# RG-LRU block reshuffle: separate completion semaphores for the x_r and z_r store DMAs, with matching waits on ScalarE and VectorE

A Trainium2 kernel in raw Bass, reviewed for correctness before it was run.

## The reference

~~~python
import math
import jax, jax.numpy as jnp
from jax import lax
import numpy as np
D_MODEL = 4096
BATCH = 1
SEQ = 256
DEPTH = 1
CHUNK = 64
Q_BLOCK = 128
HEAD_DIM = 128
ATTN_WIDTH = D_MODEL // 2
ATTN_HEADS = ATTN_WIDTH // HEAD_DIM
RNN_WIDTH = D_MODEL // 2
RNN_BLOCKS = 16
RNN_BLOCK_DIM = RNN_WIDTH // RNN_BLOCKS
CONV_W = 4
RG_C = 8.0
N_BRANCH = 2
EPS = 1e-6
IN_SPLITS = (ATTN_WIDTH, ATTN_WIDTH, ATTN_WIDTH, ATTN_WIDTH, ATTN_HEADS, RNN_WIDTH, RNN_WIDTH)
IN_COLS = sum(IN_SPLITS)
kernel_name = "hybrid_fox_rglru_gated_merge"
def _rms(xf, eps=EPS):
    return xf * lax.rsqrt(jnp.mean(jnp.square(xf), axis=-1, keepdims=True) + eps)
def _split_cols(p):
    idx = np.cumsum(IN_SPLITS)[:-1].tolist()
    return jnp.split(p, idx, axis=-1)
def _forgetting_attention(q, k, v, log_f):
    B, H, S, Dh = q.shape
    n_blocks = S // Q_BLOCK
    scale = 1.0 / math.sqrt(Dh)
    F = jnp.cumsum(log_f, axis=-1)
    k_pos = jnp.arange(S)
    def block(i):
        start = i * Q_BLOCK
        q_blk = lax.dynamic_slice_in_dim(q, start, Q_BLOCK, axis=2)
        F_q = lax.dynamic_slice_in_dim(F, start, Q_BLOCK, axis=2)
        s = jnp.einsum('bhqd,bhkd->bhqk', q_blk, k) * scale
        s = s + (F_q[..., :, None] - F[..., None, :])
        q_pos = start + jnp.arange(Q_BLOCK)
        mask = q_pos[:, None] >= k_pos[None, :]
        s = jnp.where(mask, s, jnp.float32(-1e30))
        p = jax.nn.softmax(s, axis=-1)
        return jnp.einsum('bhqk,bhkd->bhqd', p, v)
    out = lax.map(block, jnp.arange(n_blocks))
    out = jnp.transpose(out, (1, 2, 0, 3, 4)).reshape(B, H, S, Dh)
    return out
def _causal_depthwise_conv(x, w, b):
    S = x.shape[1]
    xp = jnp.pad(x, ((0, 0), (CONV_W - 1, 0), (0, 0)))
    out = b
    for tap in range(CONV_W):
        out = out + xp[:, tap:tap + S, :] * w[tap]
    return out
def _rg_lru(xr, w_rg_a, b_rg_a, w_rg_x, b_rg_x, lru_lambda):
    B, S, W = xr.shape
    xb = xr.reshape(B, S, RNN_BLOCKS, RNN_BLOCK_DIM)
    r = jax.nn.sigmoid(jnp.einsum('bsnd,nde->bsne', xb, w_rg_a).reshape(B, S, W) + b_rg_a)
    i = jax.nn.sigmoid(jnp.einsum('bsnd,nde->bsne', xb, w_rg_x).reshape(B, S, W) + b_rg_x)
    log_a = -RG_C * r * jax.nn.softplus(-lru_lambda)
    a = jnp.exp(log_a)
    mult = jnp.sqrt(-jnp.expm1(2.0 * log_a))
    bx = mult * (i * xr)
    def combine(left, right):
        a_l, b_l = left
        a_r, b_r = right
        return a_l * a_r, a_r * b_l + b_r
    _, h = lax.associative_scan(combine, (a, bx), axis=1)
    return h
def setup_inputs(seed: int = 0) -> dict:
    key = jax.random.key(seed)
    ks = jax.random.split(key, 24)
    D = D_MODEL
    f32 = jnp.float32
    nrm = lambda k, shape, s: jax.random.normal(k, shape, f32) * s
    x = nrm(ks[0], (BATCH, SEQ, D), 1.0)
    c = nrm(ks[1], (BATCH, D), 1.0)
    w_ada = nrm(ks[2], (D, 3 * D), 0.5 * D ** -0.5)
    b_ada = nrm(ks[3], (3 * D,), 0.02)
    norm_w = 1.0 + nrm(ks[4], (D,), 0.02)
    w_in = nrm(ks[5], (D, IN_COLS), D ** -0.5)
    b_f = 3.0 + nrm(ks[6], (ATTN_HEADS,), 0.5)
    q_norm_w = 1.0 + nrm(ks[7], (HEAD_DIM,), 0.02)
    k_norm_w = 1.0 + nrm(ks[8], (HEAD_DIM,), 0.02)
    conv_w = nrm(ks[9], (CONV_W, RNN_WIDTH), CONV_W ** -0.5)
    conv_b = nrm(ks[10], (RNN_WIDTH,), 0.02)
    w_rg_a = nrm(ks[11], (RNN_BLOCKS, RNN_BLOCK_DIM, RNN_BLOCK_DIM), RNN_BLOCK_DIM ** -0.5)
    b_rg_a = nrm(ks[12], (RNN_WIDTH,), 0.02)
    w_rg_x = nrm(ks[13], (RNN_BLOCKS, RNN_BLOCK_DIM, RNN_BLOCK_DIM), RNN_BLOCK_DIM ** -0.5)
    b_rg_x = nrm(ks[14], (RNN_WIDTH,), 0.02)
    a_base = jax.random.uniform(ks[15], (RNN_WIDTH,), f32, 0.9, 0.999)
    sig_l = a_base ** (1.0 / RG_C)
    lru_lambda = jnp.log(sig_l) - jnp.log1p(-sig_l)
    w_br_attn = nrm(ks[16], (ATTN_WIDTH, D), ATTN_WIDTH ** -0.5)
    w_br_rnn = nrm(ks[17], (RNN_WIDTH, D), RNN_WIDTH ** -0.5)
    w_gate = nrm(ks[18], (D, N_BRANCH * D), D ** -0.5)
    b_gate = nrm(ks[19], (N_BRANCH * D,), 0.02)
    w_out = nrm(ks[20], (D, D), D ** -0.5)
    return {"x": x, "c": c, "w_ada": w_ada, "b_ada": b_ada, "norm_w": norm_w,
            "w_in": w_in, "b_f": b_f, "q_norm_w": q_norm_w, "k_norm_w": k_norm_w,
            "conv_w": conv_w, "conv_b": conv_b, "w_rg_a": w_rg_a, "b_rg_a": b_rg_a,
            "w_rg_x": w_rg_x, "b_rg_x": b_rg_x, "lru_lambda": lru_lambda,
            "w_br_attn": w_br_attn, "w_br_rnn": w_br_rnn, "w_gate": w_gate,
            "b_gate": b_gate, "w_out": w_out}
def reference(x, c, w_ada, b_ada, norm_w, w_in, b_f, q_norm_w, k_norm_w, conv_w, conv_b,
              w_rg_a, b_rg_a, w_rg_x, b_rg_x, lru_lambda, w_br_attn, w_br_rnn, w_gate,
              b_gate, w_out):
    dt = x.dtype
    f32 = jnp.float32
    B, S, D = x.shape
    mod = jnp.dot(jax.nn.silu(c.astype(f32)), w_ada.astype(f32)) + b_ada.astype(f32)
    shift, scale, gate_res = jnp.split(mod, 3, axis=-1)
    for _layer in range(DEPTH):
        h = _rms(x.astype(f32)) * norm_w.astype(f32)
        h = (h * (1.0 + scale[:, None, :]) + shift[:, None, :]).astype(dt)
        proj = jnp.einsum('bsd,de->bse', h, w_in)
        q, k, v, z_a, f_logit, x_r, z_r = _split_cols(proj)
        def heads(t):
            return t.reshape(B, S, ATTN_HEADS, HEAD_DIM).transpose(0, 2, 1, 3).astype(f32)
        qh = _rms(heads(q)) * q_norm_w.astype(f32)
        kh = _rms(heads(k)) * k_norm_w.astype(f32)
        vh = heads(v)
        log_f = jax.nn.log_sigmoid(f_logit.astype(f32) + b_f.astype(f32))
        log_f = jnp.transpose(log_f, (0, 2, 1))
        att = _forgetting_attention(qh, kh, vh, log_f)
        att = att.transpose(0, 2, 1, 3).reshape(B, S, ATTN_WIDTH)
        y_a = (att * jax.nn.silu(z_a.astype(f32))).astype(dt)
        y_a = jnp.einsum('bsw,wd->bsd', y_a, w_br_attn)
        xc = _causal_depthwise_conv(x_r.astype(f32), conv_w.astype(f32), conv_b.astype(f32))
        hr = _rg_lru(xc, w_rg_a.astype(f32), b_rg_a.astype(f32), w_rg_x.astype(f32),
                     b_rg_x.astype(f32), lru_lambda.astype(f32))
        y_r = (hr * jax.nn.silu(z_r.astype(f32))).astype(dt)
        y_r = jnp.einsum('bsw,wd->bsd', y_r, w_br_rnn)
        g = jax.nn.sigmoid(jnp.einsum('bsd,de->bse', h, w_gate).astype(f32) + b_gate.astype(f32))
        g_a, g_r = jnp.split(g, N_BRANCH, axis=-1)
        merged = (g_a * y_a.astype(f32) + g_r * y_r.astype(f32)).astype(dt)
        out = jnp.einsum('bsd,de->bse', merged, w_out)
        x = (x.astype(f32) + gate_res[:, None, :] * out.astype(f32)).astype(dt)
    return x
_drawn_inputs = setup_inputs
def setup_inputs(seed=0):
    import zlib
    import numpy as np
    out = dict(_drawn_inputs(seed))
    spreads = {}
    factors = {'b_ada': 3.884,
     'norm_w': 8.0,
     'b_f': 6.715,
     'q_norm_w': 8.0,
     'k_norm_w': 8.0,
     'conv_b': 6.569,
     'w_rg_a': 2.871,
     'b_rg_a': 64.0,
     'b_rg_x': 41.322,
     'b_gate': 21.846}
    for name, (base, spread) in spreads.items():
        noise = np.random.default_rng([zlib.crc32(name.encode()), seed]).standard_normal(out[name].shape)
        drawn = base * np.exp(spread * noise) if base else spread * noise
        out[name] = __import__('jax').numpy.asarray(drawn.astype(out[name].dtype))
    for name, factor in factors.items():
        out[name] = (out[name] * factor).astype(out[name].dtype)
    return out
~~~

## The kernel before

This version passed the check below.

Parts that the change does not touch are left out, as marked.

~~~python
from contextlib import ExitStack
import concourse.bass as bass
from concourse import mybir
F32 = mybir.dt.float32
F32R = mybir.dt.float32r
ALU = mybir.AluOpType
ACT = mybir.ActivationFunctionType
AX = mybir.AxisListType
P = 128
D = 4096
SEQ = 256
NT = SEQ // P
KT = D // P
HEADS = 16
WIDTH = HEADS * P
BLOCKS = WIDTH // P
TAPS = 4
EPS = 1e-6
CW = 512
UK = 2
BPJ = CW // P
LAND = 4
PARTS = 2
ACCS = 2
CH = D // CW
GU = D // (UK * P)
RU = WIDTH // (UK * P)
XR_COL = 4 * WIDTH + HEADS
K_BLK, V_BLK, ZA_BLK, XR_BLK, ZR_BLK = 16, 32, 48, 64, 80
SINGLES = 6
SIZES = [1] * SINGLES + [2] * ((D // (UK * P) - SINGLES) // 2)
GROUPS = len(SIZES)
FROM_UNIT = [sum(SIZES[:g]) for g in range(GROUPS + 1)]
GROUP_OF = [g for g, size in enumerate(SIZES) for _ in range(size)]
ADA_T = D // P
CHANNELS = UK * P
FIRST_TILES = ADA_T // 2
TILE_AT = [FIRST_TILES * (k - 1) for k in FROM_UNIT]
TILES = TILE_AT[GROUPS]
FIRST_ACC = 6, 7
BY_PE, JOINED = 3, 12
WARM = 28
RING = 3
EARLY_SLOT = 0, 1, 2, 8, 9, 10, 11, 12, 13, 14
EARLY = len(EARLY_SLOT)
LAST_REST = 4
ADA_PACE = (4, 5), (10, 11)
TURN_AT, SCALE_AT, LOW_AT, READY = (0, 3, 4), (0, 5, 5), (0, 6, 7), (0, 7, 9)
LOG1P_TERMS = 7
RES_TILES = ADA_T
RES_SLOTS = 4
# ... lines 52 to 60 left out
FIRST_DONE = first_rows(ADA_T) + 1
ADA_DONE = []
for i in range(TILES):
    ADA_DONE.append((ADA_DONE[-1] if i else FIRST_DONE) + 2 // SIZES[tile_group(i)])
RING_COUNT = []
# ... lines 66 to 98 left out
PLAN = wave_plan()
ENDING = [j for j, _, k1 in PLAN if k1 == GU]
KINDS = [("za", ZA_BLK, 3 * WIDTH), ("q", 0, 0), ("k", K_BLK, WIDTH), ("v", V_BLK, 2 * WIDTH),
         ("zr", ZR_BLK, XR_COL + WIDTH), ("xr", XR_BLK, XR_COL)]
COLUMNS = {}
for place, job in enumerate(ENDING):
    kind, blk0, col0 = KINDS[place // 4]
    COLUMNS[job] = (kind, place % 4, blk0 + place % 4 * BPJ, col0 + place % 4 * CW)
JOBS = []
UNITS = []
# ... lines 109 to 114 left out
N_A = len(UNITS)
# ... lines 116 to 118 left out
N_R = len(UNITS)
# ... lines 120 to 122 left out
N_O = len(UNITS)
add_job("out", 0, GU, 0)
JOINT = (CH - 2) // 2
PATTERN = "SOOOOSOSOSOSOSOO"
SEVEN = [2 * i for i in range(PATTERN.count("S"))]
EIGHT = [p for p in range(GU) if p not in SEVEN]
JOINT_AT, SEVEN_AT = [], []
# ... lines 130 to 139 left out
N_END = len(UNITS)
add_job("out", CH - 1, GU, 0)
N_ALL = len(UNITS)
SEVENS = len(SEVEN)
COMB_AT = {N_O + 6 + 2 * i if i < 4 else N_O + GU + 2 + 4 * (i - 4): i for i in range(SEVENS)}
X_AT = [N_R + 24, N_R + 48]
def side(n):
    return (n - JOBS[UNITS[n][0]][2]) % 2
N_W_JOBS = len(PLAN)
def last_unit(j):
    return JOBS[j][2] + JOBS[j][3] - 1
THIRD_END = group_last(GROUPS - 1)
ACC_OF, PRIOR = [], []
for j, (kind, index, u0, units, _) in enumerate(JOBS):
    free = [a for a in range(ACCS + 1) if a < ACCS or kind == "w" and u0 + units <= THIRD_END]
    users = {a: max((i for i in range(j) if ACC_OF[i] == a), default=-1) for a in free}
    ACC_OF.append(min(free, key=lambda a: (users[a], a)))
    PRIOR.append(users[ACC_OF[j]])
FIRST_OUT = next(j for j in range(len(JOBS)) if JOBS[j][0] == "out")
LEFT_ACC, RIGHT_ACC = 1 - ACC_OF[FIRST_OUT], ACC_OF[FIRST_OUT]
for j in range(FIRST_OUT + 1, len(JOBS)):
    ACC_OF[j] = LEFT_ACC
LAST_THIRD = max(j for j in range(len(JOBS)) if ACC_OF[j] == ACCS)
# ... lines 163 to 167 left out
SEEDED = [j for j in range(len(JOBS)) if seeded(j)]
FREED = []
# ... lines 170 to 179 left out
FINAL = {}
for j, (kind, index, *_) in enumerate(JOBS):
    if kind == "w" and index[2]:
        FINAL[COLUMNS[index[0]][:2]] = j
# ... lines 184 to 186 left out
EMPTY_AT, SILU_AT = {}, {}
# ... lines 188 to 192 left out
N_F = group_at(GROUPS - 1, READY) + 1
STATS_AT, n_stats, stat_u = {}, 0, 0
for what, blk0 in (("q", 0), ("k", K_BLK)):
    for i in range(4):
        stat_u = max(stat_u, last_unit(FINAL[what, i]) + 3)
        for b in range(BPJ):
            for t in range(NT):
                if len(STATS_AT.get(stat_u, [])) == 3:
                    stat_u += 1
                STATS_AT.setdefault(stat_u, []).append((FINAL[what, i], blk0 + i * BPJ + b, t))
N_RQK = stat_u + 1
N_HEAD = max(N_RQK + 4, last_unit(FINAL["v", 3]) + 3, N_A - 39)
HEAD_STEPS = ("turn", "score", "probs", "value", "y")
PE_ORDER = ("score", "value", "y", "probs", "turn")
ACT_ORDER = ("turn", "probs", "score", "y")
DVE_ORDER = ("score", "probs", "value", "y")
HEADS_AT = {}
for h in range(HEADS):
    for i, step in enumerate(HEAD_STEPS):
        HEADS_AT.setdefault(N_HEAD + (h + i) * 5 // 2, {})[step] = h
N_HEADS_END = max(HEADS_AT)
FROW_AT = {}
# ... lines 215 to 217 left out
RG_EVERY = 10
RSUM_AT = [N_R + (q + 1) * 2 * (GU + RU) for q in range(CH // 2)]
RG_START = [max(N_HEADS_END + 3, N_A + 11) + RG_EVERY * n for n in range(BLOCKS)]
assert RG_START[-1] + RG_EVERY + 10 <= N_R + 5
MT_AT = {N_O - RU + 1 + 2 * k: k for k in range(CH)}
RES_AT = {}
# ... lines 224 to 241 left out
def build(nc, x, c, w_ada, b_ada, norm_w, w_in, b_f, q_norm_w, k_norm_w, conv_w, conv_b,
# ... lines 243 to 245 left out
    with ctx:
# ... lines 247 to 254 left out
        def psum(name, shape):
            return ctx.enter_context(nc.psum_tensor(name, shape, F32))
        def sem(name):
            return ctx.enter_context(nc.semaphore(name))
        K = 1024
# ... lines 260 to 266 left out
        wide = lambda g: [P, 2, SIZES[g] * CHANNELS]
        acc_first = [at(f"acc_first{r}", wide(0), F32, r_hi + u * 2 * K) for r, u in enumerate(FIRST_ACC)]
        acc = [None] + [at(f"acc{g}", wide(g), F32, sums_at(g)) for g in range(1, GROUPS)]
        acc_lo = [None] + [at(f"acc_lo{g}", wide(g), F32R, sums_at(g)) for g in range(1, GROUPS)]
# ... lines 271 to 277 left out
        ya_lo = at("ya_lo", [P, HEADS, NT, P], F32R, blk(K_BLK))
        yr_hi = at("yr_hi", [P, BLOCKS, NT, P], F32R, blk(XR_BLK))
        yr_lo = at("yr_lo", [P, BLOCKS, NT, P], F32R, blk(ZR_BLK))
        merged = at("merged", [P, CH, NT, CW], F32, blk(V_BLK))
        xz = at("xz", [P, 2, BPJ, 2, NT, 32], F32, blk(V_BLK + 28))
        res_gate = at("res_gate", [P, CH, CW], F32, blk(0))
        res_land = at("res_land", [P, RES_SLOTS, 2 * CW], F32, blk(K_BLK))
# ... lines 285 to 368 left out
        accs = [ps_acc[:, 0], ps_acc[:, 1], ps_t[:].rearrange("p a b c d -> p a (b c d)")]
        turned_bank = lambda i: ps_acc[:, i // NT % ACCS, i % NT].rearrange("p (k t d) -> p k t d", k=2, t=NT)
        first_columns = lambda s, kk: (ps_c, ps_d)[kk][:, s * P:(s + 1) * P]
        landed = [sem(f"landed{i}") for i in range(LAND)]
        ada_first_in = [sem(f"ada_first_in{i}") for i in range(FIRST_TILES)]
        ada_last_in = sem("ada_last_in")
        ada_in = [sem(f"ada_in{i}") for i in range(RING)]
        hi_rdy, hi_used = sem("hi_rdy"), sem("hi_used")
        split_done, unit_done = sem("split_done"), sem("unit_done")
        acc_free, acc_copied = sem("acc_free"), sem("acc_copied")
        ada_used, dve_step = sem("ada_used"), sem("dve_step")
        c_in, small_in, bf_in = sem("c_in"), sem("small_in"), sem("bf_in")
        x_in = [sem(f"x_in{t}") for t in range(NT)]
        silu_c = sem("silu_c")
        consts, cols_t, cols_rdy = sem("consts"), sem("cols_t"), sem("cols_rdy")
        c_sig, ss_rdy, ms_rdy, rt_rdy, rstd_rdy = (sem("c_sig"), sem("ss_rdy"), sem("ms_rdy"),
                                                   sem("rt_rdy"), sem("rstd_rdy"))
        xs_rdy, xt_t, xt_rdy = sem("xs_rdy"), sem("xt_t"), sem("xt_rdy")
        seeded = sem("seeded")
        colsum, mod_rdy, h_rnd, h_rdy = sem("colsum"), sem("mod_rdy"), sem("h_rnd"), sem("h_rdy")
        sums_hi, sums_lo, modc_rdy = sem("sums_hi"), sem("sums_lo"), sem("modc_rdy")
        first_modc, first_rnd = sem("first_modc"), sem("first_rnd")
        sp_in, sp_e = sem("sp_in"), sem("sp_e")
        wf_in, wf_hi, wf_rdy, f_done, f_shift = (sem("wf_in"), sem("wf_hi"), sem("wf_rdy"),
                                                      sem("f_done"), sem("f_shift"))
        lf_in, lf_e, f_sum, f_kept = sem("lf_in"), sem("lf_e"), sem("f_sum"), sem("f_kept")
        f_zero, f_turned, f_cols, f_row_in, masked = (sem("f_zero"), sem("f_turned"), sem("f_cols"),
                                                      [sem(f"f_row_in{i}") for i in range(2)], sem("masked"))
        stat, stat_ms, stat_sq = sem("stat"), sem("stat_ms"), sem("stat_sq")
        z_sum, z_sig = sem("z_sum"), sem("z_sig")
        qn_rdy, fh_rdy, turned, qkt_rdy = sem("qn_rdy"), sem("fh_rdy"), sem("turned"), sem("qkt_rdy")
        scored, mx_rdy, pr_rdy, pr_t, prt_rdy = (sem("scored"), sem("mx_rdy"), sem("pr_rdy"),
                                                 sem("pr_t"), sem("prt_rdy"))
        valued, rden_rdy, y_rdy, y_t, ya_h, ya_rdy = (sem("valued"), sem("rden_rdy"), sem("y_rdy"), sem("y_t"), sem("ya_h"),
                                            sem("ya_rdy"))
        bias_in, gate_rdy, gate_used = sem("bias_in"), sem("gate_rdy"), sem("gate_used")
        wrg_in, xz_t, xz_in, tap0, xc_rdy, rg_done = (sem("wrg_in"), sem("xz_t"), sem("xz_in"), sem("tap0"), sem("xc_rdy"),
                                               sem("rg_done"))
        wrg_h, wrg_split, xc_h, xc_split = sem("wrg_h"), sem("wrg_split"), sem("xc_h"), sem("xc_split")
        ri_rdy, m2_rdy, mult_rdy, hh_rdy, yr_h, yr_rdy = (sem("ri_rdy"), sem("m2_rdy"),
                                                          sem("mult_rdy"), sem("hh_rdy"),
                                                          sem("yr_h"), sem("yr_rdy"))
        res_in = [sem(f"res_in{i}") for i in range(RES_SLOTS)]
        res_used, racc_h, racc_rdy, ones_rdy = (sem("res_used"), sem("racc_h"), sem("racc_rdy"),
                                                sem("ones_rdy"))
        rsum, rg_rdy, rbias_in = sem("rsum"), sem("rg_rdy"), sem("rbias_in")
        merged_rdy, mt_t, mt_h, mt_rdy = sem("merged_rdy"), sem("mt_t"), sem("mt_h"), sem("mt_rdy")
        y_x, x_last_in = sem("y_x"), sem("x_last_in")
        ot_rdy, out_rdy = sem("ot_rdy"), sem("out_rdy")
        four_in = [sem(f"four_in{i}") for i in range(2)]
        comb_in, comb_rdy, comb_h, comb_l = sem("comb_in"), sem("comb_rdy"), sem("comb_h"), sem("comb_l")
        tsum_rdy, seven_hi, seven_lo, seven_done = (sem("tsum_rdy"), sem("seven_hi"), sem("seven_lo"),
                                                    sem("seven_done"))
        first_kept, mixed_free, plain_kept, joined = (sem("first_kept"), sem("mixed_free"), sem("plain_kept"),
                                                      sem("joined"))
        stored, added = sem("stored"), sem("added")
        freed_sem = {"act": acc_copied, "dve": acc_free}
        rows = lambda w: w.rearrange("(k p) n -> p k n", p=P)
        w_in_v, w_gate_v, w_out_v = rows(w_in), rows(w_gate), rows(w_out)
        w_ba_v, w_br_v = rows(w_br_attn), rows(w_br_rnn)
        ada_v = w_ada.rearrange("(p t) (s n) -> p t s n", t=ADA_T, s=3)
        x_v = x.rearrange("b (t p) n -> p (b t) n", p=P)
        y_v = y.rearrange("b (t p) n -> p (b t) n", p=P)
        def weights(n):
            j, k = UNITS[n]
            kind, index = JOBS[j][:2]
            src, col = {"w": (w_in_v, 0), "ga": (w_gate_v, 0), "gr": (w_gate_v, D), "ba": (w_ba_v, 0),
                        "br": (w_br_v, 0), "out": (w_out_v, 0), "pair": (w_out_v, 0)}[kind]
            if kind == "pair":
                col = (1 + 2 * index + side(n)) * CW
            else:
                col += COLUMNS[index[0]][3] if kind == "w" else index * CW
            return src[:, k * UK:(k + 1) * UK, col:col + CW]
        mt_ps = ps_t[:].rearrange("p a b c d -> p (a b) c d")
        f_dram = nc.dram_tensor("f_dram", (HEADS, SEQ), F32).ap()
        block = ctx.enter_context(nc.Block())
        @block.gpsimd
        def _(pool):
            pool.memset(ident[:], 0.0).then_inc(consts, 1)
            pool.memset(mask[:], 0.0).then_inc(consts, 1)
            pool.memset(ones[:], 1.0).then_inc(consts, 1)
            pool.wait_ge(consts, 3)
            pool.affine_select(out=ident[:], in_=ident[:], compare_op=ALU.not_equal, fill=1.0,
                               base=0, pattern=[[-1, P]], channel_multiplier=1).then_inc(consts, 1)
            pool.affine_select(out=mask[:], in_=mask[:], compare_op=ALU.is_ge, fill=-1e30,
                               base=0, pattern=[[-1, P]], channel_multiplier=1).then_inc(consts, 1)
            pool.wait_ge(ada_used, group_done(GROUPS - 1))
            pool.memset(wf_parts[:, :, 1].bitcast(F32), 0.0).then_inc(f_zero, 1)
            pool.wait_ge(f_cols, 1)
            for h in range(HEADS):
                pool.wait_ge(f_row_in[h % 2], h // 2 * 16 + 16)
                if h:
                    pool.wait_ge(masked, h)
                pool.tensor_scalar(f_diff[:, 0], f_row[:, h % 2, 0:P], f_col[:, 0, h:h + 1], None, ALU.subtract
                                   ).then_inc(fh_rdy, 1)
                pool.tensor_scalar(f_diff[:, 1:3].rearrange("p a s -> p (a s)"), f_row[:, h % 2], f_col[:, 1, h:h + 1],
                                   None, ALU.subtract).then_inc(fh_rdy, 1)
                pool.wait_ge(fh_rdy, h * 3 + 2)
                pool.tensor_tensor(f_diff[:, 0:3:2], f_diff[:, 0:3:2], mask[:].unsqueeze(1).to_broadcast([P, 2, P]),
                                   ALU.subtract).then_inc(fh_rdy, 1)
            for n in range(BLOCKS):
                pool.wait_ge(xz_t, 2 * n + 2)
                for i in range(BPJ):
                    for jj in range(BPJ):
                        for s, b0 in enumerate((XR_BLK, ZR_BLK)):
                            pool.dma_start(store[32 * jj:32 * jj + 32, b0 + n, :, 32 * i:32 * i + 32],
                                           xz[32 * i:32 * i + 32, n % 2, jj, s]).then_inc(xz_in, 16)
            pool.wait_ge(y_x, 16 * len(X_AT))
            pool.wait_ge(out_rdy, 1)
            pool.dma_start(y_v[:, :, 0:CW], plain[:, 2:4], accum_op=ALU.add).then_inc(added, 16)
            for q in range(JOINT):
                pool.wait_ge(out_rdy, q + 2)
                for i in range(2):
                    cc = 2 * q + 1 + i
                    pool.dma_start(y_v[:, :, cc * CW:(cc + 1) * CW], whole[:, 2 * i:2 * i + 2], accum_op=ALU.add
                                   ).then_inc(added, 16)
        @block.sync
        def _(sp_):
            def load(n):
                if n >= LAND:
                    sp_.wait_ge(split_done, n - LAND + 1)
                sp_.dma_start(land[:, n % LAND], weights(n)).then_inc(landed[n % LAND], 16)
            def load_first(a):
                for r in range(2):
                    sp_.dma_start(ada_first[:, a, r], ada_v[:, 2 * a + r, 0:2, 0:CHANNELS]).then_inc(
                        ada_last_in if (a, r) == (FIRST_TILES - 1, 1) else ada_first_in[a], 16)
            def load_ada(i):
                g = tile_group(i)
                rows, c0, c1 = 2 // SIZES[g], FROM_UNIT[g] * CHANNELS, FROM_UNIT[g + 1] * CHANNELS
                if i < EARLY:
                    slot = EARLY_SLOT[i]
                    sp_.wait_ge(ada_used, first_rows(2 * slot + 2))
                    dst, landed_sem = ada_first[:, slot].rearrange("p t s n -> p (t s n)"), ada_first_in[slot]
                else:
                    b = i - EARLY
                    if b >= RING:
                        sp_.wait_ge(ada_used, ADA_DONE[i - RING])
                    if i == TILE_AT[GROUPS - 1]:
                        sp_.wait_ge(colsum, GROUPS)
                    dst, landed_sem = ada_ring[:, b % RING].rearrange("p a n -> p (a n)"), ada_in[b % RING]
                dst = dst.rearrange("p (t s n) -> p t s n", t=rows, s=2)
                for r in range(rows):
                    sp_.dma_start(dst[:, r], ada_v[:, (i - TILE_AT[g]) * rows + r, 0:2, c0:c1]).then_inc(landed_sem, 16)
            def load_four(s):
                if s >= 2:
# ... lines 514 to 516 left out
                q, p = s // SEVENS, SEVEN[s % SEVENS]
                for i, kk in enumerate((1, 0)):
                    sp_.dma_start(four[:, s % 2, 2 * i:2 * i + 2].rearrange("p a n -> p (a n)"),
                                  w_out_v[:, p * UK + kk, (1 + 2 * q) * CW:(3 + 2 * q) * CW]
# ... lines 521 to 530 left out
            for n in range(N_ALL):
# ... lines 532 to 546 left out
                for b in range(BLOCKS):
                    if n == RG_START[b] + 6:
                        if b == 0:
                            sp_.wait_ge(scored, HEADS)
                        else:
                            sp_.wait_ge(wrg_split, b)
                        sp_.dma_start(wrg[:, 0], w_rg_a[b]).then_inc(wrg_in, 16)
                        sp_.dma_start(wrg[:, 1], w_rg_x[b]).then_inc(wrg_in, 16)
                if N_A <= n < N_O:
                    g, u = divmod(n - N_A, GU + RU)
# ... lines 557 to 594 left out
        def _(act):
# ... lines 596 to 611 left out
            def mod_tiles(g):
                act.wait_ge(modc_rdy, g)
                if g == 1:
                    act.wait_ge(xt_rdy, KT // 2)
                for kk, k in enumerate(range(KT)[blocks(g)]):
                    part = xt[:, k].rearrange("p t d -> p (t d)")
                    act.activation(part, part, ACT.Identity, bias=modc[:, 0, kk:kk + 1], scale=modc[:, 1, kk:kk + 1]
# ... lines 619 to 653 left out
                for b in range(4):
                    take_xt(i * 4 + b)
            hi(0)
            act.wait_ge(first_modc, UK)
            for k in range(1, UK):
                round_first(k)
            hi(1)
            def head_step(step, h):
                if step == "turn":
                    act.wait_ge(turned, h + 1)
                    if h:
                        act.wait_ge(scored, h)
                    act.activation(qkt[:, 0], tq[:, 0:2].rearrange("p a b -> p (a b)"), ACT.Copy,
                                   scale=cols[:, 98:99]).then_inc(qkt_rdy, 1)
                    act.activation(qkt[:, 1], tq[:, 2:4].rearrange("p a b -> p (a b)"), ACT.Copy
                                   ).then_inc(qkt_rdy, 1)
                if step == "score":
                    act.wait_ge(mx_rdy, 2 * h + 2)
                    if h:
                        act.wait_ge(pr_t, h)
                    act.activation(pr[:, 0], ps_s[:, 0], ACT.Exp, bias=mx[:, 0:1],
                                   accum_out=den[:, h % 2, 0:1]).then_inc(pr_rdy, 1)
                    act.activation(pr[:, 1:3], ps_s[:, 1:3], ACT.Exp, bias=mx[:, 1:2],
                                   accum_out=den[:, h % 2, 1:2]).then_inc(pr_rdy, 1)
                if step == "probs":
                    act.wait_ge(pr_t, h + 1)
                    if h:
                        act.wait_ge(valued, h)
                    act.activation(prt[:], ps_p, ACT.Copy).then_inc(prt_rdy, 1)
                if step == "y":
                    act.wait_ge(y_t, h + 1)
                    if h < HEADS - 1:
                        act.wait_ge(y_rdy, 2 * h + 4)
                    act.activation(ya_hi[:, h], ps_y, ACT.Copy).then_inc(ya_h, 1)
            def rg_step(off, n):
                if off == 6:
                    act.wait_ge(xz_in, (n + 1) * 32 * BPJ * BPJ)
                    if n:
                        act.wait_ge(hh_rdy, n)
                    act.activation(xc[:], seq(XR_BLK + n), ACT.Identity,
                                   bias=prm[:, 64 + n:65 + n], scale=prm[:, 48 + n:49 + n]).then_inc(tap0, 1)
                if off == 7:
                    act.wait_ge(wrg_in, n * 32 + 32)
                    if n:
                        act.wait_ge(ri_rdy, n * 4)
                    act.activation(wrg_hi[:], wrg[:], ACT.Copy).then_inc(wrg_h, 1)
                if off == 8:
                    act.wait_ge(xc_rdy, n + 1)
                    act.activation(xc_hi[:], xc[:], ACT.Copy).then_inc(xc_h, 1)
                if off == RG_EVERY + 2:
                    act.wait_ge(rg_done, n + 1)
                    act.activation(ri[:, 0], ps_g[:, 0], ACT.Sigmoid, bias=prm[:, 80 + n:81 + n]
                                   ).then_inc(ri_rdy, 1)
                    act.activation(ri[:, 1], ps_g[:, 1], ACT.Sigmoid, bias=prm[:, 96 + n:97 + n]
                                   ).then_inc(ri_rdy, 1)
                    act.wait_ge(ri_rdy, n * 4 + 1)
                    act.activation(th[:], ri[:, 0], ACT.Tanh, scale=sp[:, 0, n:n + 1]).then_inc(ri_rdy, 1)
                if off == RG_EVERY + 3:
                    act.activation(av[:], ri[:, 0], ACT.Exp, scale=sp[:, 1, n:n + 1]).then_inc(ri_rdy, 1)
                if off == RG_EVERY + 5:
                    act.wait_ge(m2_rdy, n + 1)
                    act.activation(bx[:], bx[:], ACT.Sqrt, scale=2.0).then_inc(mult_rdy, 1)
                if off == RG_EVERY + 7:
                    act.wait_ge(hh_rdy, n + 1)
                    act.activation(yr_hi[:, n].rearrange("p t d -> p (t d)"), hh[:], ACT.Copy).then_inc(yr_h, 1)
            def mt_round(k):
                act.wait_ge(mt_t, k + 1)
                act.activation(h_hi[:, k * BPJ:(k + 1) * BPJ], mt_ps, ACT.Copy).then_inc(mt_h, 1)
            def seed(j):
                index = JOBS[j][1]
                prior = FREED[[i for i in range(j) if JOBS[i][0] == "w" and JOBS[i][1][0] == index[0]][-1]]
                act.wait_ge(freed_sem[prior[0]], prior[1])
                emptied = FREED[PRIOR[j]]
                act.wait_ge(freed_sem[emptied[0]], emptied[1])
                b0 = COLUMNS[index[0]][2]
                act.activation(accs[ACC_OF[j]].rearrange("p t (b d) -> p t b d", d=P),
                               store[:, b0:b0 + BPJ].rearrange("p b t d -> p t b d"), ACT.Copy).then_inc(seeded, 1)
            def keep_tiles(i):
                act.wait_ge(mt_t, i + 1)
# ... lines 733 to 768 left out
            for n in range(PARTS, N_ALL):
# ... lines 770 to 787 left out
                if n - PARTS == last_unit(j) and FREED[j][0] == "act":
                    act.wait_ge(unit_done, n - PARTS + 1)
                    b0 = COLUMNS[JOBS[j][1][0]][2]
                    act.activation(store[:, b0:b0 + BPJ].rearrange("p b t d -> p t b d"),
                                   accs[ACC_OF[j]].rearrange("p t (b d) -> p t b d", d=P), ACT.Copy
                                   ).then_inc(acc_copied, 1)
# ... lines 794 to 823 left out
                if n - 1 in EMPTY_AT:
                    for j in EMPTY_AT[n - 1]:
                        if is_silu(j):
                            n_silu += 1
                            act.wait_ge(z_sum, n_silu)
                            b0 = COLUMNS[JOBS[j][1][0]][2]
                            act.activation(store[:, b0:b0 + BPJ].rearrange("p b t d -> p t b d"),
                                           accs[ACC_OF[j]].rearrange("p t (b d) -> p t b d", d=P),
                                           ACT.Sigmoid).then_inc(z_sig, 1)
# ... lines 833 to 853 left out
        def _(dve):
# ... lines 855 to 897 left out
            def mod_columns(g, k0, k1, sums, *signal):
# ... lines 899 to 901 left out
                if g:
                    if SIZES[g] == 1:
                        st.did(dve.transpose(acc[g][:].rearrange("p s n -> p (s n)"), ps_c[:]))
                    else:
                        for i, rows in enumerate((ps_c, ps_d)):
                            st.did(dve.transpose(acc[g][:, i], rows[:]))
                    st.sync()
# ... lines 909 to 1013 left out
            def empty(j):
# ... lines 1015 to 1017 left out
                if kind == "w":
                    b0 = COLUMNS[index[0]][2]
                    part = store[:, b0:b0 + BPJ]
                    view = sums.rearrange("p t (b d) -> p b t d", d=P)
                    jobs = [i for i in range(j) if JOBS[i][0] == "w" and JOBS[i][1][0] == index[0]]
# ... lines 1023 to 1101 left out
            def silu_mul(j):
                b0 = COLUMNS[JOBS[j][1][0]][2]
                part = store[:, b0:b0 + BPJ]
                dve.tensor_tensor(part, accs[ACC_OF[j]].rearrange("p t (b d) -> p b t d", d=P), part,
                                  ALU.mult).then_inc(acc_free, 1)
# ... lines 1107 to 1138 left out
            def head_pre(h):
                if h:
                    dve.wait_ge(turned, h)
                qk = store[:, 0:2 * HEADS].rearrange("p (s b) t d -> p s b t d", s=2)
                r = rqk[:].rearrange("p (s b) t -> p s b t", s=2)
                for s in range(2):
                    dve.tensor_tensor(qn[:, s], qk[:, s, h], r[:, s, h].unsqueeze(2).to_broadcast([P, NT, P]),
                                      ALU.mult).then_inc(qn_rdy, 1)
            def head_step(step, h):
                if step == "score":
                    dve.wait_ge(scored, h + 1)
                    dve.wait_ge(fh_rdy, h * 3 + 3)
                    st.did(dve.tensor_tensor(ps_s, ps_s, f_diff[:], ALU.subtract), masked, h + 1)
                    st.sync()
                    if h:
                        dve.wait_ge(pr_rdy, h * 2)
                    dve.tensor_reduce(mx[:, 0:1], ps_s[:, 0], AX.X, ALU.max, negate=True).then_inc(mx_rdy, 1)
                    dve.tensor_reduce(mx[:, 1:2], ps_s[:, 1:3], AX.XY, ALU.max, negate=True).then_inc(mx_rdy, 1)
                if step == "probs":
                    dve.wait_ge(pr_rdy, 2 * h + 2)
                    dve.reciprocal(rden[:, h % 2], den[:, h % 2]).then_inc(rden_rdy, 1)
                if step == "value":
                    dve.wait_ge(rden_rdy, h + 1)
                    dve.wait_ge(valued, h + 1)
                    if h:
                        dve.wait_ge(y_t, h)
                    for t in range(NT):
                        dve.scalar_tensor_tensor(yt[:, t], ps_o[:, t], rden[:, h % 2, t:t + 1], store[:, ZA_BLK + h, t],
                                                 ALU.mult, ALU.mult).then_inc(y_rdy, 1)
                if step == "y":
                    dve.wait_ge(ya_h, h + 1)
                    dve.tensor_tensor(ya_lo[:, h], ps_y, ya_hi[:, h].bitcast(F32), ALU.subtract
                                      ).then_inc(ya_rdy, 1)
            def rg_step(off, n):
                if off == 0:
                    if n >= 2:
                        dve.wait_ge(xz_in, (n - 1) * 32 * BPJ * BPJ)
                    for s, b in enumerate((XR_BLK, ZR_BLK)):
                        dve.transpose(xz[:, n % 2, :, s].rearrange("p j t b -> p t j b"),
                                      store[:, b + n].rearrange("p t (j a) -> p t j a", j=BPJ)).then_inc(xz_t, 1)
                if off == 7:
                    dve.wait_ge(tap0, n + 1)
                    for back in range(1, TAPS):
                        tap = n + 16 * (TAPS - 1 - back)
                        st.did(dve.scalar_tensor_tensor(
                            xc[:, back:], seq(XR_BLK + n)[:, :SEQ - back],
                            prm[:, tap:tap + 1], xc[:, back:], ALU.mult, ALU.add),
                            *((xc_rdy, n + 1) if back == TAPS - 1 else ()))
                        st.sync()
                if off == 8:
                    dve.wait_ge(wrg_h, n + 1)
                    dve.tensor_tensor(wrg_lo[:], wrg[:], wrg_hi[:].bitcast(F32), ALU.subtract).then_inc(wrg_split, 1)
                if off == 9:
                    dve.wait_ge(xc_h, n + 1)
                    dve.tensor_tensor(xc_lo[:], xc[:], xc_hi[:].bitcast(F32), ALU.subtract).then_inc(xc_split, 1)
                if off == RG_EVERY + 2:
                    dve.wait_ge(ri_rdy, n * 4 + 3)
                    st.did(dve.tensor_scalar(bx[:], th[:], 1.0, None, ALU.add))
                    st.sync()
                    st.did(dve.reciprocal(bx[:], bx[:]))
                if off == RG_EVERY + 3:
                    st.sync()
                    dve.scalar_tensor_tensor(bx[:], th[:], 1.3e-35, bx[:], ALU.max, ALU.mult
                                             ).then_inc(m2_rdy, 1)
                if off == RG_EVERY + 5:
                    dve.wait_ge(mult_rdy, n + 1)
                    dve.wait_ge(ri_rdy, n * 4 + 4)
                    if n:
                        dve.wait_ge(yr_h, n)
                    for b in (ri[:, 1], xc[:]):
                        st.did(dve.tensor_tensor(bx[:], bx[:], b, ALU.mult))
                        st.sync()
                    st.did(dve.tensor_tensor_scan(hh[:], av[:], bx[:], 0.0, ALU.mult, ALU.add))
                    st.sync()
                    st.did(dve.tensor_tensor(hh[:], seq(ZR_BLK + n), hh[:], ALU.mult), hh_rdy, n + 1)
                if off == RG_EVERY + 8:
                    dve.wait_ge(yr_h, n + 1)
                    dve.tensor_tensor(yr_lo[:, n].rearrange("p t d -> p (t d)"), hh[:],
                                      yr_hi[:, n].rearrange("p t d -> p (t d)").bitcast(F32),
                                      ALU.subtract).then_inc(yr_rdy, 1)
            def res_sum(q, t):
                i = q * RES_TILES + t
                dve.wait_ge(res_in[i % RES_SLOTS], i // RES_SLOTS * 16 + 16)
                src = res_land[:, i % RES_SLOTS]
                if t == 0:
                    if q:
                        dve.wait_ge(rsum, q)
                    else:
                        dve.wait_ge(yr_rdy, BLOCKS)
                    ins = dve.tensor_scalar(racc[:], src, cvec[:, 0:1], None, ALU.mult)
                else:
                    dve.wait_ge(res_used, i)
                    ins = dve.scalar_tensor_tensor(racc[:], src, cvec[:, t:t + 1], racc[:], ALU.mult, ALU.add)
                ins.then_inc(res_used, 1)
            def mt_lo(k):
                dve.wait_ge(mt_h, k + 1)
                if k < SEVENS:
                    dve.wait_ge(comb_in, k + 1)
                dve.tensor_tensor(h_lo[:, k * BPJ:(k + 1) * BPJ], mt_ps,
                                  h_hi[:, k * BPJ:(k + 1) * BPJ].bitcast(F32), ALU.subtract).then_inc(mt_rdy, 1)
            ada_at = {}
            for i in range(TILES):
                ada_at.setdefault(ada_use(i), []).append(i)
            n_silu = 0
            for n in range(N_ALL):
                soon = [j for j in EMPTY_AT.get(n, []) if j + 1 < len(JOBS) and JOBS[j + 1][3] <= 2 and n > THIRD_END]
                for j in soon:
                    empty(j)
                if n >= PARTS:
                    lo(n)
                if n in COMB_AT:
# ... lines 1250 to 1316 left out
                if n - 2 in RSUM_AT:
                    q = RSUM_AT.index(n - 2)
                    dve.wait_ge(rsum, q + 1)
                    dve.wait_ge(rbias_in, q * 16 + 16)
                    for i, bank in enumerate((ps_c, ps_d)):
                        dve.tensor_tensor(res_gate[:, 2 * q + i], bank[:], res_gate[:, 2 * q + i], ALU.add
                                          ).then_inc(rg_rdy, 1)
# ... lines 1324 to 1333 left out
        def _(pe):
# ... lines 1335 to 1470 left out
            def sum_ada(g):
# ... lines 1472 to 1478 left out
                else:
                    parts = [(bank, a[g][:, s]) for s, bank in enumerate((ps_c, ps_d)) for a in (acc_hi, acc_lo)]
                for i, (bank, part) in enumerate(parts):
                    ins = pe.matmul(bank[:], ones_r[:], part, start=i % 2 == 0, stop=i % 2 == 1)
                ins.then_inc(colsum, 1)
# ... lines 1484 to 1539 left out
            def rg_step(off, n):
                if off == RG_EVERY:
# ... lines 1542 to 1545 left out
                    for s in range(2):
                        pe.matmul(ps_g[:, s], wrg_hi[:, s], xc_hi[:], start=True, stop=False)
                        pe.matmul(ps_g[:, s], wrg_hi[:, s], xc_lo[:], start=False, stop=False)
                        ins = pe.matmul(ps_g[:, s], wrg_lo[:, s], xc_hi[:], start=False, stop=True)
                    ins.then_inc(rg_done, 1)
            def mt_turn(k):
                if k:
                    pe.wait_ge(mt_rdy, k)
                    pe.wait_ge(comb_in, min(k, SEVENS))
                pe.wait_ge(gate_used, k + 1)
                for kk in range(BPJ):
                    for t in range(NT):
                        ins = pe.transpose(mt_ps[:, kk, t], merged[:, k, t, kk * P:(kk + 1) * P], ident[:])
# ... lines 1559 to 1586 left out
            for n in range(N_ALL):
# ... lines 1588 to 1616 left out
                if n in RSUM_AT:
                    q = RSUM_AT.index(n)
                    pe.wait_ge(racc_rdy, q + 1)
                    if q:
                        pe.wait_ge(rg_rdy, 2 * q)
                    for i, bank in enumerate((ps_c, ps_d)):
                        pe.matmul(bank[:], ones_r[:], racc_hi[:, i * CW:(i + 1) * CW], start=True, stop=False)
                        ins = pe.matmul(bank[:], ones_r[:], racc_lo[:, i * CW:(i + 1) * CW], start=False, stop=True)
# ... lines 1625 to 1627 left out
_INS = ["x", "c", "w_ada", "b_ada", "norm_w", "w_in", "b_f", "q_norm_w", "k_norm_w", "conv_w", "conv_b",
        "w_rg_a", "b_rg_a", "w_rg_x", "b_rg_x", "lru_lambda", "w_br_attn", "w_br_rnn", "w_gate", "b_gate",
        "w_out"]
def kernel(**inputs):
# ... lines 1632 to 1636 left out
    for name in _INS:
        a = np.ascontiguousarray(inputs[name])
        arrays[f"in_{name}"] = a
        args.append(nc.dram_tensor(f"in_{name}", a.shape, mybir.dt.from_np(a.dtype), kind="ExternalInput").ap())
    out = nc.dram_tensor("out_y", (1, SEQ, D), F32, kind="ExternalOutput").ap()
# ... lines 1642 to 1645 left out
~~~

## The change

The 32 GpSimd DMAs per recurrent block that write the 32×32-transposed x_r and z_r back into `store` used to share `xz_in`, so the convolution's first tap waited for both halves. The change sends the x_r half first and counts it on `xr_in`, and counts the z_r half on `zr_in`. ScalarE can then start the convolution once x_r has landed. VectorE waits for z_r only just before the final gating multiply that reads it.

~~~diff
--- before.py
+++ after.py
@@ -401,9 +401,9 @@
                                                  sem("pr_t"), sem("prt_rdy"))
         valued, rden_rdy, y_rdy, y_t, ya_h, ya_rdy = (sem("valued"), sem("rden_rdy"), sem("y_rdy"), sem("y_t"), sem("ya_h"),
                                             sem("ya_rdy"))
         bias_in, gate_rdy, gate_used = sem("bias_in"), sem("gate_rdy"), sem("gate_used")
-        wrg_in, xz_t, xz_in, tap0, xc_rdy, rg_done = (sem("wrg_in"), sem("xz_t"), sem("xz_in"), sem("tap0"), sem("xc_rdy"),
+        wrg_in, xz_t, xr_in, zr_in, tap0, xc_rdy, rg_done = (sem("wrg_in"), sem("xz_t"), sem("xr_in"), sem("zr_in"), sem("tap0"), sem("xc_rdy"),
                                                sem("rg_done"))
         wrg_h, wrg_split, xc_h, xc_split = sem("wrg_h"), sem("wrg_split"), sem("xc_h"), sem("xc_split")
         ri_rdy, m2_rdy, mult_rdy, hh_rdy, yr_h, yr_rdy = (sem("ri_rdy"), sem("m2_rdy"),
                                                           sem("mult_rdy"), sem("hh_rdy"),
@@ -467,13 +467,13 @@
                 pool.tensor_tensor(f_diff[:, 0:3:2], f_diff[:, 0:3:2], mask[:].unsqueeze(1).to_broadcast([P, 2, P]),
                                    ALU.subtract).then_inc(fh_rdy, 1)
             for n in range(BLOCKS):
                 pool.wait_ge(xz_t, 2 * n + 2)
-                for i in range(BPJ):
-                    for jj in range(BPJ):
-                        for s, b0 in enumerate((XR_BLK, ZR_BLK)):
+                for s, (b0, landed_sem) in enumerate(((XR_BLK, xr_in), (ZR_BLK, zr_in))):
+                    for i in range(BPJ):
+                        for jj in range(BPJ):
                             pool.dma_start(store[32 * jj:32 * jj + 32, b0 + n, :, 32 * i:32 * i + 32],
-                                           xz[32 * i:32 * i + 32, n % 2, jj, s]).then_inc(xz_in, 16)
+                                           xz[32 * i:32 * i + 32, n % 2, jj, s]).then_inc(landed_sem, 16)
             pool.wait_ge(y_x, 16 * len(X_AT))
             pool.wait_ge(out_rdy, 1)
             pool.dma_start(y_v[:, :, 0:CW], plain[:, 2:4], accum_op=ALU.add).then_inc(added, 16)
             for q in range(JOINT):
@@ -686,9 +686,9 @@
                         act.wait_ge(y_rdy, 2 * h + 4)
                     act.activation(ya_hi[:, h], ps_y, ACT.Copy).then_inc(ya_h, 1)
             def rg_step(off, n):
                 if off == 6:
-                    act.wait_ge(xz_in, (n + 1) * 32 * BPJ * BPJ)
+                    act.wait_ge(xr_in, (n + 1) * 16 * BPJ * BPJ)
                     if n:
                         act.wait_ge(hh_rdy, n)
                     act.activation(xc[:], seq(XR_BLK + n), ACT.Identity,
                                    bias=prm[:, 64 + n:65 + n], scale=prm[:, 48 + n:49 + n]).then_inc(tap0, 1)
@@ -1171,9 +1171,9 @@
                                       ).then_inc(ya_rdy, 1)
             def rg_step(off, n):
                 if off == 0:
                     if n >= 2:
-                        dve.wait_ge(xz_in, (n - 1) * 32 * BPJ * BPJ)
+                        dve.wait_ge(zr_in, (n - 1) * 16 * BPJ * BPJ)
                     for s, b in enumerate((XR_BLK, ZR_BLK)):
                         dve.transpose(xz[:, n % 2, :, s].rearrange("p j t b -> p t j b"),
                                       store[:, b + n].rearrange("p t (j a) -> p t j a", j=BPJ)).then_inc(xz_t, 1)
                 if off == 7:
@@ -1209,8 +1209,9 @@
                         st.did(dve.tensor_tensor(bx[:], bx[:], b, ALU.mult))
                         st.sync()
                     st.did(dve.tensor_tensor_scan(hh[:], av[:], bx[:], 0.0, ALU.mult, ALU.add))
                     st.sync()
+                    dve.wait_ge(zr_in, (n + 1) * 16 * BPJ * BPJ)
                     st.did(dve.tensor_tensor(hh[:], seq(ZR_BLK + n), hh[:], ALU.mult), hh_rdy, n + 1)
                 if off == RG_EVERY + 8:
                     dve.wait_ge(yr_h, n + 1)
                     dve.tensor_tensor(yr_lo[:, n].rearrange("p t d -> p (t d)"), hh[:],
~~~

## The check

The check is the build for the chip, then a run in the instruction-level simulator with its race detector on. The run must end, and the outputs must be finite and agree with the reference within bounds. The ways it can end:

A. it passes
B. a data race: two accesses to the same memory (SBUF, PSUM or DRAM) that nothing orders, a PSUM bank conflict among them
C. a semaphore race: a wait that different increments can meet, or an increment or clear that is not ordered with a wait and can change what the wait sees
D. deadlock or hang: instructions wait on each other for ever, whether the build finds the cycle, the simulator stops, or the run times out
E. NaN or inf turns up in an output or on the way
F. wrong values: finite, but they differ from the reference by more than the check allows
G. a read of memory that was never written or still holds another tile's data, or an access out of bounds
H. the build refuses the kernel: no space, an operand or instruction that the hardware rules do not allow, or a check of the builder such as low-precision accumulation
I. the chip stops the program with an error

## The review, before the run

**Counts.** Per block, BPJ·BPJ = 16 DMAs of +16 go to each semaphore, so 256 each. `xr_in >= (n + 1) * 16 * BPJ * BPJ` and `zr_in >= (n + 1) * 16 * BPJ * BPJ` are the right totals, and both end at 4096 after 16 blocks. Every wait can be reached, because Pool issues block n after `xz_t >= 2n + 2` and waits on nothing later. No deadlock was found.

**Semaphore budget.** One more semaphore makes about 150 in the visible code.

**xr_in across blocks.**
- Block n+1's x_r DMAs need `xz_t >= 2n + 4`, which VectorE's off 0 of block n+1 provides.
- VectorE has by then passed off 7 of block n (10 units per block), where it waits `tap0 >= n + 1`.
- ScalarE raises that only after `xr_in >= (n+1)*256`.
- All x_r increments of block n are therefore in before any of block n+1 can be issued. Safe.

**xz reuse (two slots).** Off 0 of block n overwrites both halves of `xz[:, n % 2]`.
- The z_r half is covered by `zr_in >= (n-1)*256`, provided that value really means blocks 0..n-2.
- The x_r half no longer has a direct wait, but off 7 of block n-2 waited on `tap0`, which follows `xr_in`. That is transitively ordered.

**Reads of store.** ScalarE's first tap and VectorE's other taps read only `seq(XR_BLK + n)`, and both follow `xr_in`. The only visible reader of z_r after the reshuffle is `dve.tensor_tensor(hh[:], seq(ZR_BLK + n), hh[:], ALU.mult)`. `yr_hi` and `yr_lo` overwrite these blocks at offs 17 and 18, after `hh_rdy`. Addresses, shapes, dtypes and numerics do not change.

**zr_in across blocks.** This place deserves the least trust. The new wait sits in off `RG_EVERY + 5` = 15 of block n. Off 0 of block n+1 runs at `RG_START[n] + 10`, five units earlier on the same engine. With s = RG_START[0]:

- s: VectorE transposes block 0, `xz_t` = 2, and Pool issues 16 x_r DMAs and 16 z_r DMAs.
- s+6 and s+7: ScalarE and VectorE pass on `xr_in` = 256 alone. Nothing has looked at `zr_in`.
- s+10: VectorE transposes block 1. The `n >= 2` guard means no `zr_in` wait, so `xz_t` = 4. Pool may issue block 1's 16 x_r and 16 z_r DMAs, and the latter also increment `zr_in`.
- s+15: VectorE waits `zr_in >= 256`. Up to 512 increments can be outstanding or landed, from 32 DMAs.

No engine waits for block 0's z_r before block 1's z_r DMAs start. In steady state off 0 of block n+1 waits only for `n * 256`, which is blocks up to n-1, so block n is again uncovered.

The wait for (n+1)·256 can therefore be met partly by block n+1's increments while one of block n's transfers is unfinished. The Trainium skill's "DMA: Bandwidth & Descriptors" says that two DMAs in flight on one semaphore let an earlier target pass on the later transfer's engine completions, and that issue order on a queue does not order completion. Issuing x_r first does not help, since Pool never waits on `xr_in` or `zr_in`.

The old code did not have this hole. ScalarE waited for all 512 increments of block n on `xz_in`, and `tap0` carried that to VectorE before it released block n+1. Elsewhere the kernel gives overlapping transfers their own semaphores (`f_row_in[h % 2]`, `landed[n % LAND]`, `res_in[i % RES_SLOTS]`). Here `zr_in` would need two, indexed by `n % 2`, or a wait for block n's z_r before off 0 of block n+1.

**Consequence.** The gating multiply could read z_r bytes that have not landed. In the simulator, fifteen units of slack probably leave the values right. The race detector should object to the wait itself first, although it could report the unordered write and read of `store` instead.

Chances: A 10%, B 10%, C 75%, D 2%, E 0.5%, F 1%, G 0.5%, H 0.5%, I 0.5%.

Forecast: C

## The result

The version failed with a semaphore race.

~~~text
SemaphoreRace: DVE (I-11684) waits for semaphore $202 zr_in >= 256, which can be met by Pool (I-295) (incremented it to 16), Pool (I-296) (incremented it to 32), Pool (I-297) (incremented it to 48), Pool (I-298) (incremented it to 64), Pool (I-299) (incremented it to 80), Pool (I-300) (incremented it to 96), Pool (I-301) (incremented it to 112), Pool (I-302) (incremented it to 128), Pool (I-303) (incremented it to 144), Pool (I-304) (incremented it to 160), Pool (I-305) (incremented it to 176), Pool (I-306) (incremented it to 192), Pool (I-307) (incremented it to 208), Pool (I-308) (incremented it to 224), Pool (I-309) (incremented it to 240), Pool (I-310) (incremented it to 256) and also by Pool (I-328) (incremented it to 272), Pool (I-329) (incremented it to 288), Pool (I-330) (incremented it to 304), Pool (I-331) (incremented it to 320), Pool (I-332) (incremented it to 336), Pool (I-333) (incremented it to 352), Pool (I-334) (incremented it to 368), Pool (I-335) (incremented it to 384), Pool (I-336) (incremented it to 400), Pool (I-337) (incremented it to 416), Pool (I-338) (incremented it to 432), Pool (I-339) (incremented it to 448), Pool (I-340) (incremented it to 464), Pool (I-341) (incremented it to 480), Pool (I-342) (incremented it to 496), Pool (I-343) (incremented it  [cut]
~~~

## The repair

A later version passed the same check. Against the failing version:

~~~diff
--- before.py
+++ after.py
@@ -396,19 +396,19 @@
                                                       [sem(f"f_row_in{i}") for i in range(2)], sem("masked"))
         stat, stat_ms, stat_sq = sem("stat"), sem("stat_ms"), sem("stat_sq")
         z_sum, z_sig = sem("z_sum"), sem("z_sig")
         qn_rdy, fh_rdy, turned, qkt_rdy = sem("qn_rdy"), sem("fh_rdy"), sem("turned"), sem("qkt_rdy")
         scored, mx_rdy, pr_rdy, pr_t, prt_rdy = (sem("scored"), sem("mx_rdy"), sem("pr_rdy"),
                                                  sem("pr_t"), sem("prt_rdy"))
         valued, rden_rdy, y_rdy, y_t, ya_h, ya_rdy = (sem("valued"), sem("rden_rdy"), sem("y_rdy"), sem("y_t"), sem("ya_h"),
                                             sem("ya_rdy"))
         bias_in, gate_rdy, gate_used = sem("bias_in"), sem("gate_rdy"), sem("gate_used")
-        wrg_in, xz_t, xr_in, zr_in, tap0, xc_rdy, rg_done = (sem("wrg_in"), sem("xz_t"), sem("xr_in"), sem("zr_in"), sem("tap0"), sem("xc_rdy"),
+        wrg_in, xz_t, xr_in, zr_in, tap0, xc_rdy, rg_done = (sem("wrg_in"), sem("xz_t"), [sem(f"xr_in{i}") for i in range(2)], [sem(f"zr_in{i}") for i in range(2)], sem("tap0"), sem("xc_rdy"),
                                                sem("rg_done"))
         wrg_h, wrg_split, xc_h, xc_split = sem("wrg_h"), sem("wrg_split"), sem("xc_h"), sem("xc_split")
         ri_rdy, m2_rdy, mult_rdy, hh_rdy, yr_h, yr_rdy = (sem("ri_rdy"), sem("m2_rdy"),
                                                           sem("mult_rdy"), sem("hh_rdy"),
                                                           sem("yr_h"), sem("yr_rdy"))
         res_in = [sem(f"res_in{i}") for i in range(RES_SLOTS)]
         res_used, racc_h, racc_rdy, ones_rdy = (sem("res_used"), sem("racc_h"), sem("racc_rdy"),
                                                 sem("ones_rdy"))
         rsum, rg_rdy, rbias_in = sem("rsum"), sem("rg_rdy"), sem("rbias_in")
@@ -462,19 +462,19 @@
                 pool.tensor_scalar(f_diff[:, 0], f_row[:, h % 2, 0:P], f_col[:, 0, h:h + 1], None, ALU.subtract
                                    ).then_inc(fh_rdy, 1)
                 pool.tensor_scalar(f_diff[:, 1:3].rearrange("p a s -> p (a s)"), f_row[:, h % 2], f_col[:, 1, h:h + 1],
                                    None, ALU.subtract).then_inc(fh_rdy, 1)
                 pool.wait_ge(fh_rdy, h * 3 + 2)
                 pool.tensor_tensor(f_diff[:, 0:3:2], f_diff[:, 0:3:2], mask[:].unsqueeze(1).to_broadcast([P, 2, P]),
                                    ALU.subtract).then_inc(fh_rdy, 1)
             for n in range(BLOCKS):
                 pool.wait_ge(xz_t, 2 * n + 2)
-                for s, (b0, landed_sem) in enumerate(((XR_BLK, xr_in), (ZR_BLK, zr_in))):
+                for s, (b0, landed_sem) in enumerate(((XR_BLK, xr_in[n % 2]), (ZR_BLK, zr_in[n % 2]))):
                     for i in range(BPJ):
                         for jj in range(BPJ):
                             pool.dma_start(store[32 * jj:32 * jj + 32, b0 + n, :, 32 * i:32 * i + 32],
                                            xz[32 * i:32 * i + 32, n % 2, jj, s]).then_inc(landed_sem, 16)
             pool.wait_ge(y_x, 16 * len(X_AT))
             pool.wait_ge(out_rdy, 1)
             pool.dma_start(y_v[:, :, 0:CW], plain[:, 2:4], accum_op=ALU.add).then_inc(added, 16)
             for q in range(JOINT):
                 pool.wait_ge(out_rdy, q + 2)
@@ -681,19 +681,19 @@
                         act.wait_ge(valued, h)
                     act.activation(prt[:], ps_p, ACT.Copy).then_inc(prt_rdy, 1)
                 if step == "y":
                     act.wait_ge(y_t, h + 1)
                     if h < HEADS - 1:
                         act.wait_ge(y_rdy, 2 * h + 4)
                     act.activation(ya_hi[:, h], ps_y, ACT.Copy).then_inc(ya_h, 1)
             def rg_step(off, n):
                 if off == 6:
-                    act.wait_ge(xr_in, (n + 1) * 16 * BPJ * BPJ)
+                    act.wait_ge(xr_in[n % 2], (n // 2 + 1) * 16 * BPJ * BPJ)
                     if n:
                         act.wait_ge(hh_rdy, n)
                     act.activation(xc[:], seq(XR_BLK + n), ACT.Identity,
                                    bias=prm[:, 64 + n:65 + n], scale=prm[:, 48 + n:49 + n]).then_inc(tap0, 1)
                 if off == 7:
                     act.wait_ge(wrg_in, n * 32 + 32)
                     if n:
                         act.wait_ge(ri_rdy, n * 4)
                     act.activation(wrg_hi[:], wrg[:], ACT.Copy).then_inc(wrg_h, 1)
@@ -1166,19 +1166,20 @@
                         dve.scalar_tensor_tensor(yt[:, t], ps_o[:, t], rden[:, h % 2, t:t + 1], store[:, ZA_BLK + h, t],
                                                  ALU.mult, ALU.mult).then_inc(y_rdy, 1)
                 if step == "y":
                     dve.wait_ge(ya_h, h + 1)
                     dve.tensor_tensor(ya_lo[:, h], ps_y, ya_hi[:, h].bitcast(F32), ALU.subtract
                                       ).then_inc(ya_rdy, 1)
             def rg_step(off, n):
                 if off == 0:
                     if n >= 2:
-                        dve.wait_ge(zr_in, (n - 1) * 16 * BPJ * BPJ)
+                        dve.wait_ge(xr_in[n % 2], n // 2 * 16 * BPJ * BPJ)
+                        dve.wait_ge(zr_in[n % 2], n // 2 * 16 * BPJ * BPJ)
                     for s, b in enumerate((XR_BLK, ZR_BLK)):
                         dve.transpose(xz[:, n % 2, :, s].rearrange("p j t b -> p t j b"),
                                       store[:, b + n].rearrange("p t (j a) -> p t j a", j=BPJ)).then_inc(xz_t, 1)
                 if off == 7:
                     dve.wait_ge(tap0, n + 1)
                     for back in range(1, TAPS):
                         tap = n + 16 * (TAPS - 1 - back)
                         st.did(dve.scalar_tensor_tensor(
                             xc[:, back:], seq(XR_BLK + n)[:, :SEQ - back],
@@ -1204,19 +1205,19 @@
                     dve.wait_ge(mult_rdy, n + 1)
                     dve.wait_ge(ri_rdy, n * 4 + 4)
                     if n:
                         dve.wait_ge(yr_h, n)
                     for b in (ri[:, 1], xc[:]):
                         st.did(dve.tensor_tensor(bx[:], bx[:], b, ALU.mult))
                         st.sync()
                     st.did(dve.tensor_tensor_scan(hh[:], av[:], bx[:], 0.0, ALU.mult, ALU.add))
                     st.sync()
-                    dve.wait_ge(zr_in, (n + 1) * 16 * BPJ * BPJ)
+                    dve.wait_ge(zr_in[n % 2], (n // 2 + 1) * 16 * BPJ * BPJ)
                     st.did(dve.tensor_tensor(hh[:], seq(ZR_BLK + n), hh[:], ALU.mult), hh_rdy, n + 1)
                 if off == RG_EVERY + 8:
                     dve.wait_ge(yr_h, n + 1)
                     dve.tensor_tensor(yr_lo[:, n].rearrange("p t d -> p (t d)"), hh[:],
                                       yr_hi[:, n].rearrange("p t d -> p (t d)").bitcast(F32),
                                       ALU.subtract).then_inc(yr_rdy, 1)
             def res_sum(q, t):
                 i = q * RES_TILES + t
                 dve.wait_ge(res_in[i % RES_SLOTS], i // RES_SLOTS * 16 + 16)
~~~

## Why

**The fault.** All sixteen blocks raise one semaphore, `zr_in`, when their z_r transfers land. The wait for block n's share stands after the instructions that let block n+1 raise it. The wait is `dve.wait_ge(zr_in, (n + 1) * 16 * BPJ * BPJ)` at off `RG_EVERY + 5`, which is off 15. Block n+1 starts at off 10 of block n, because `RG_START` steps by `RG_EVERY` = 10.

**Order of events for blocks 0 and 1**, with s the unit at which block 0 starts:
- At s, VectorE transposes block 0 and raises `xz_t` to 2. Pool issues 16 x_r DMAs and then 16 z_r DMAs. The z_r DMAs bring `zr_in` up to 16 · 16 = 256.
- At s+6 ScalarE's first tap waits for `xr_in`, and at s+7 VectorE's other taps wait for `tap0`. Neither depends on z_r.
- At s+10, VectorE transposes block 1. The guard `if n >= 2:` means no `zr_in` wait, so `xz_t` reaches 4 and Pool may issue block 1's DMAs.
- At s+15, VectorE waits for `zr_in >= 256`. Up to 512 may be pending or landed. Fifteen block 0 transfers and one block 1 transfer also make 256.

**The message.** It lists I-295 to I-310, which are sixteen increments up to 256, and then I-328 onward, starting at 272. The seventeen numbers between fit Pool's one `wait_ge(xz_t, ...)` and the sixteen x_r DMAs of the next block. The second set is therefore block 1's z_r.

The off 0 wait of block 2 has the same target, `(2 - 1) * 256`. The message does not say which of the two I-11684 is. The off 15 wait of block 0 comes first in VectorE's order.

Before the change, ScalarE waited for all 512 of block n on `xz_in`. `tap0` carried that to VectorE at off 7, before off 0 of block n+1. Splitting the count removed z_r from that chain.

**The repair.** Three lines remove the fault:
- the pair `[sem(f"zr_in{i}") for i in range(2)]`;
- the increment on `zr_in[n % 2]`;
- the wait `zr_in[n % 2]` at `(n // 2 + 1) * 16 * BPJ * BPJ`.

Blocks n and n+1 now count on different semaphores. The next user of block n's semaphore is block n+2. Its DMAs need off 0 of block n+2, at off 20 of block n. VectorE has by then passed off 15 of block n, so all 256 are in before any further increment. This orders the transfers and does not merely quiet the check.

The off 0 wait on `zr_in[n % 2]` had to be rewritten for the pair. Its value is one that VectorE already waited for at off 15 of block n-2.

By the code, the `xr_in` pair is not needed. Block n+1's x_r DMAs follow off 7 of block n, which waits on `tap0`, which ScalarE raises only after block n's `xr_in` count. The added off 0 wait on `xr_in[n % 2]` repeats that same ordering. A version with only `zr_in` paired was not run, and the one message printed does not show whether the checker would have objected to `xr_in` next.

## On a chip

It could do harm: the gating multiply might read parts of `seq(ZR_BLK + n)` before the reshuffled z_r lands, which would give finite but wrong numbers from the old layout. The Trainium skill's "DMA: Bandwidth & Descriptors" reports stale reads on trn2 when two DMAs in flight share one semaphore. Whether the fifteen units from the release of block n's DMAs at off 0 to the read at off 15 would hide it in this kernel is not shown.

## The review in hindsight

The review named the fault and the letter. The deciding step was to place the new wait against the next block's release in VectorE's own order: off 15 of block n against off 0 of block n+1, which "runs at `RG_START[n] + 10`, five units earlier on the same engine". It then checked that the `n >= 2` guard leaves blocks 0 and 1 uncovered, and that the old chain through `tap0` had covered z_r. Its sets of increments match the message, and its proposed pair indexed by `n % 2` is the repair's.

One point was left open. Under "xz reuse" the off 0 wait was called good "provided that value really means blocks 0..n-2", and the condition was never closed. At off 0 of block 2 the target is again 256 while block 1's z_r DMAs may be in flight.

## What to carry to other kernels

When one DMA completion semaphore is split so that a consumer can start earlier, list what the old wait also ordered, above all the release of the next trip's DMAs. For each cumulative wait, find the instruction that lets the next trip increment the same semaphore. If that instruction can run before this wait, an earlier one or an explicit drain has shown that every increment in the count is in, and no earlier wait or drain has shown it by the time of this wait, a count of DMA completions is ambiguous. Then give each trip that can be in flight its own semaphore, indexed by slot, and check that a slot's next user is released only after the wait on its previous use.
